# A change to a kernel

A Trainium2 kernel in raw Bass. Each change is traced through the code before it is run; then its result is given, and at the end why.

## The inputs

From the reference program:

~~~python
D_MODEL = 1024
BATCH = 1
SEQ = 256
DEPTH = 2
DEC_BATCH = 8
DEC_SEQ = 1
PAST_LEN = 1024
PAGE_SIZE = 128
N_POOL_LAYERS = (DEPTH + 1) // 2
N_NSA_LAYERS = DEPTH // 2
POOL_WINDOWS = (2, 4, 8, 16)
N_POOL_GROUPS = len(POOL_WINDOWS)
POOL_GROUP = D_MODEL // N_POOL_GROUPS
POOL_BUF = max(POOL_WINDOWS) - 1
N_HEADS = 16
HEAD_DIM = D_MODEL // N_HEADS
N_KV_HEADS = 4
GQA = N_HEADS // N_KV_HEADS
CMP_BLOCK = 32
SLC_BLOCK = 64
SLC_TOPK = 16
WINDOW = 512
Q_BLOCK = 64
N_BRANCH = 3
KV_W = N_KV_HEADS * HEAD_DIM
Q_W = N_HEADS * HEAD_DIM
NSA_IN_COLS = Q_W + 6 * KV_W + N_BRANCH * N_HEADS
FORCE_BONUS = 1000.0
D_FF = 3584
N_EXPERTS = 8
TOP_K = 2
EPS = 1e-6
NEG = -1e30
kernel_name = 'pool_nsa_hybrid_decode_step'
_drawn_inputs = setup_inputs
def setup_inputs(seed: int = 0) -> dict:
    key = jax.random.key(seed)
    k = jax.random.split(key, 24)
    f32 = jnp.float32
    n_pages = PAST_LEN // PAGE_SIZE
    n_used = DEC_BATCH * n_pages
    n_phys = n_used + n_used // 4
    win_buf = min(WINDOW, PAST_LEN)
    def nrm(kk, shape, s):
        return jax.random.normal(kk, shape, f32) * s
    page_table = jax.random.permutation(k[5], n_phys)[:n_used].astype(jnp.int32).reshape(DEC_BATCH, n_pages)
    return {
        'x_prompt': nrm(k[0], (BATCH, SEQ, D_MODEL), 1.0),
        'x_sample': nrm(k[1], (DEC_BATCH, DEC_SEQ, D_MODEL), 1.0),
        'state_pool': nrm(k[2], (N_POOL_LAYERS, DEC_BATCH, POOL_BUF, D_MODEL), 1.0),
        'cache_kv': nrm(k[3], (N_NSA_LAYERS, n_phys, PAGE_SIZE, 4, N_KV_HEADS, HEAD_DIM), 1.0),
        'state_win': nrm(k[4], (N_NSA_LAYERS, DEC_BATCH, win_buf, 2, N_KV_HEADS, HEAD_DIM), 1.0),
        'page_table': page_table,
        'norm_mix': 1.0 + nrm(k[6], (DEPTH, D_MODEL), 0.05),
        'w_pool': nrm(k[7], (N_POOL_LAYERS, N_POOL_GROUPS, POOL_GROUP, POOL_GROUP), POOL_GROUP ** -0.5),
        'pool_scale': 0.5 + nrm(k[8], (N_POOL_LAYERS, D_MODEL), 0.05),
        'w_nsa_in': nrm(k[9], (N_NSA_LAYERS, D_MODEL, NSA_IN_COLS), D_MODEL ** -0.5),
        'w_cmp_k': (1.0 + nrm(k[10], (N_NSA_LAYERS, CMP_BLOCK, N_KV_HEADS), 0.1)) / CMP_BLOCK,
        'w_cmp_v': (1.0 + nrm(k[11], (N_NSA_LAYERS, CMP_BLOCK, N_KV_HEADS), 0.1)) / CMP_BLOCK,
        'w_nsa_out': nrm(k[12], (N_NSA_LAYERS, Q_W, D_MODEL), Q_W ** -0.5),
        'norm_ffn': 1.0 + nrm(k[13], (DEPTH, D_MODEL), 0.05),
        'w_ffn_gate': nrm(k[14], (N_POOL_LAYERS, D_MODEL, D_FF), D_MODEL ** -0.5),
        'w_ffn_up': nrm(k[15], (N_POOL_LAYERS, D_MODEL, D_FF), D_MODEL ** -0.5),
        'w_ffn_down': nrm(k[16], (N_POOL_LAYERS, D_FF, D_MODEL), D_FF ** -0.5),
        'w_router': nrm(k[17], (N_NSA_LAYERS, D_MODEL, N_EXPERTS), D_MODEL ** -0.5),
        'w_moe_gate': nrm(k[18], (N_NSA_LAYERS, N_EXPERTS, D_MODEL, D_FF), D_MODEL ** -0.5),
        'w_moe_up': nrm(k[19], (N_NSA_LAYERS, N_EXPERTS, D_MODEL, D_FF), D_MODEL ** -0.5),
        'w_moe_down': nrm(k[20], (N_NSA_LAYERS, N_EXPERTS, D_FF, D_MODEL), D_FF ** -0.5),
        'norm_final': 1.0 + nrm(k[21], (D_MODEL,), 0.05),
    }
def setup_inputs(seed=0):
    import zlib
    import numpy as np
    out = dict(_drawn_inputs(seed))
    spreads = {}
    factors = {'w_cmp_k': 8.0, 'w_cmp_v': 6.163}
    for name, (base, spread) in spreads.items():
        noise = np.random.default_rng([zlib.crc32(name.encode()), seed]).standard_normal(out[name].shape)
        drawn = base * np.exp(spread * noise) if base else spread * noise
        out[name] = __import__('jax').numpy.asarray(drawn.astype(out[name].dtype))
    for name, factor in factors.items():
        out[name] = (out[name] * factor).astype(out[name].dtype)
    return out
~~~

## The kernel

This version passes the check below. Parts that the changes do not touch are left out, as marked.

~~~python
from contextlib import ExitStack
import numpy as np
import concourse.bass as bass
from concourse import mybir
F32 = mybir.dt.float32
I32 = mybir.dt.int32
ALU = mybir.AluOpType
ACT = mybir.ActivationFunctionType
AX = mybir.AxisListType.X
P = 128
D = 1024
NC = D // P
TP = 256
TS = 8
T = TP + TS
EPS = 1e-6
NEG = -1e30
POOL_WINDOWS = (2, 4, 8, 16)
POOL_BUF = 15
NH, NKV, GQA, HD = 16, 4, 4, 64
KVW = NKV * HD
QW = NH * HD
PAST = 1024
PAGE = 128
NPAGE = PAST // PAGE
CMP = 32
NCMP_P = TP // CMP
NCMP_D = PAST // CMP
SLC = 64
NSLC_D = PAST // SLC
WIN = 512
FORCE = 1000.0
SCALE = HD ** -0.5
DFF = 3584
NE = 8
FG = 512
NG = DFF // FG
FS = FG // P
NSLOT = 7
TILE = NC * FG
TT = T // 3
CT = 32
NT = 3
CAP = NT * CT
NTC = 3
MAXI = NE + 8
EXPERT_TILES = 3 * NG
USES_BEFORE = 4
LOOP0 = NE - 1
MOE_ORDER = [(0, 0), (1, 0)] + [x for g in range(1, NG) for x in ((0, g), (1, g), (2, g - 1))] + [(2, NG - 1)]
SLOPES = np.exp2(-8.0 * np.arange(1, NH + 1, dtype=np.float32) / NH).astype(np.float32)
# ... lines 52 to 69 left out
    kp, g, k2 = np.arange(2)[:, None, None], np.arange(4)[None, :, None], np.arange(2)[None, None, :]
# ... lines 71 to 91 left out
def const_columns():
    at, cols = 0, {}
    for name, a in constants().items():
        cols[name] = (at, a.shape[1])
        at += a.shape[1]
    return cols, at
class Steps:
    def __init__(self, eng, sem):
        self.eng, self.sem, self.n, self.per, self.it = eng, sem, 0, 0, None
    def __call__(self, ins):
        ins.then_inc(self.sem, 1)
        self.n += 1
    def settle(self):
        if self.it is None:
            self.eng.wait_ge(self.sem, self.n)
        else:
            self.eng.wait_ge(self.sem, self.it * self.per + self.n)
    def loop(self, it, per):
        self.it, self.per, self.start = it, per, self.n
    def end(self):
        assert self.n - self.start == self.per, (self.n - self.start, self.per)
        self.it = None
def bc(ap, axis, n):
    shape = list(ap.shape)
    shape.insert(axis, n)
    return ap.unsqueeze(axis).to_broadcast(shape)
def build(nc, x_prompt, x_sample, state_pool, cache_kv, state_win, page_table, norm_mix, w_pool, pool_scale,
# ... lines 119 to 123 left out
    with ctx:
        def sb(name, shape, dt=F32):
            return ctx.enter_context(nc.sbuf_tensor(name, shape, dt))
        def sem(name):
            return ctx.enter_context(nc.semaphore(name))
        mm = nc.tensor.matmul
        tr = nc.tensor.transpose
# ... lines 131 to 133 left out
        def K(name, rows=P):
            a, n = cols[name]
            return cst[0:rows, a:a + n]
# ... lines 137 to 153 left out
        AR = 15800
        arena = sb("arena", [P, AR])
        banks = ctx.enter_context(nc.psum_tensor("banks", [P, 8, 512], F32))
        def carve(base, *sizes):
            out, at = [], 0
            for n in sizes:
                out.append(base[:, at:at + n])
                at += n
            assert at <= base.shape[1], (at, base.shape)
            return out
# ... lines 164 to 185 left out
        KC_, VC_, KS_, VS_, KW_, VW_ = range(6)
# ... lines 187 to 198 left out
        KPART_SLOT = (5, 6, 0, 1, 2, 0)
        kpart = [ring[:, KPART_SLOT[p], :].rearrange("p (i c n) -> p i c n", i=4, c=4) for p in range(6)]
        V_BUF = (3, 5, 6, 1, 2, 0, 3, 1)
# ... lines 202 to 206 left out
        picked = arena[:, 4752:4752 + 512]
        cmp_rows = vcz_f.rearrange("p (m d) -> p m d", m=2 * TS)
        KT = kt_f.rearrange("p (s i t) -> p s i t", s=2, i=4)
        vcT = vcT_f.rearrange("p (b a n) -> p b a n", b=TS, a=2)
        kcT = kcT_f.rearrange("p (b a n) -> p b a n", b=TS, a=2)
        PR_f, PT_f = carve(ring[:, (Q_SLOT0 + 1) % NSLOT, :], 4 * 512, 4 * 512)
        odn = sc_w[:, 0:2 * KVW].rearrange("p (b n) -> p b n", b=2)
        PR = PR_f.rearrange("p (s r t) -> p s r t", s=4, r=2)
        PT = PT_f.rearrange("p (s t) -> p s t", s=4)
        pst = pst_f.rearrange("p (s n r) -> p s n r", s=4, n=4)
        NEG_MAX, SUM, INV_SUM, WEIGHT = range(4)
# ... lines 218 to 248 left out
        xt_ps, xt_act, xt_dve, st_ps, st_sb, vec_ps, vec_sb, wkT_ps, wkT_sb, wb_ready = (
            sem(n) for n in ("xt_ps", "xt_act", "xt_dve", "st_ps", "st_sb", "vec_ps", "vec_sb", "wkT_ps", "wkT_sb",
                             "wb_ready"))
        sq_ready, ms_ready, rms_ready, h_ready = (sem(n) for n in ("sq_ready", "ms_ready", "rms_ready", "h_ready"))
        po_ps, po_sb, pooled, mixed, pool_added = (sem(n) for n in ("po_ps", "po_sb", "pooled", "mixed", "pool_added"))
        gu_ps, silu_done, hid_done, down_ps, ffn_added = (sem(n) for n in (
            "gu_ps", "silu_done", "hid_done", "down_ps", "ffn_added"))
        proj_ps, proj_act, proj_dve, nat_ps, nat_act, nat_dve, gates_ps, gate_e, gates_ready = (sem(n) for n in (
            "proj_ps", "proj_act", "proj_dve", "nat_ps", "nat_act", "nat_dve", "gates_ps", "gate_e", "gates_ready"))
        qz_zero, qz_ready, cp_ready, vcp_ps, vcp_sb, rep_ps, vcz_ready, cs_ps, cs_in, cs_exp, cs_w, pcT_ps, pcT_sb = (
            sem(n) for n in ("qz_zero", "qz_ready", "cp_ready", "vcp_ps", "vcp_sb", "rep_ps", "vcz_ready", "cs_ps",
                             "cs_in", "cs_exp", "cs_w", "pcT_ps", "pcT_sb"))
        kt_ps, kt_act, kt_dve, sc_done, comp_ps, comp_read, picked_all, xc_ps, kc_sb, kc_used = (sem(n) for n in (
            "kt_ps", "kt_act", "kt_dve", "sc_done", "comp_ps", "comp_read", "picked_all", "xc_ps", "kc_sb", "kc_used"))
        dec_read, dec_max, dec_exp, imp_in, imp_ps, gd_ps, dprob = (sem(n) for n in (
            "dec_read", "dec_max", "dec_exp", "imp_in", "imp_ps", "gd_ps", "dprob"))
        ps_ps, ps_in, ps_max, ps_exp, pw_ready, pt_ps, pt_sb, pv_done, o_sb = (sem(n) for n in (
            "ps_ps", "ps_in", "ps_max", "ps_exp", "pw_ready", "pt_ps", "pt_sb", "pv_done", "o_sb"))
        vcn_ps, vcn_sb, pdt_ps, pdt_sb, od_ps, od_sb, wo_ps, wo_added = (sem(n) for n in (
            "vcn_ps", "vcn_sb", "pdt_ps", "pdt_sb", "od_ps", "od_sb", "wo_ps", "wo_added"))
        xn_ps, xn_act, xn_dve, lg_ps, top_gap, top_exp, sel_ready, pos_ps, table_ready = (sem(n) for n in (
            "xn_ps", "xn_act", "xn_dve", "lg_ps", "top_gap", "top_exp", "sel_ready", "pos_ps", "table_ready"))
        P_ready, G_ready, xe_ps, xe_sb, mgu_ps, msilu, mhid, mt_ps, mt_sb, mdn_ps = (sem(n) for n in (
            "P_ready", "G_ready", "xe_ps", "xe_sb", "mgu_ps", "msilu", "mhid", "mt_ps", "mt_sb", "mdn_ps"))
        gt_ps, gt_sb, yn_sb, so_ps, so_added, yt_ps, yt_act, yt_dve, y_stored = (sem(n) for n in (
            "gt_ps", "gt_sb", "yn_sb", "so_ps", "so_added", "yt_ps", "yt_act", "yt_dve",
            "y_stored"))
# ... lines 276 to 282 left out
        N_PROJ = 21
        ROUNDS = 12
        def slot_view(s, shape):
            if shape == "up":
                return ring[:, s, :].rearrange("p (c f) -> p c f", c=NC)
            return ring[:, s, :].rearrange("p (q n) -> p q n", q=FS)
        def extra(s):
            return 16 if s in (O_TILE0 % NSLOT, (O_TILE0 + 1) % NSLOT) else 0
        def wait_tile(eng, t):
            eng.wait_ge(tile_in[t % NSLOT], 16 * (t // NSLOT + 1) + (16 if t >= O_TILE0 else 0))
        def wait_expert_tile(eng, i, j):
            s, u = j % NSLOT, j // NSLOT
            eng.wait_ge(tile_in[s], i * (16 * 3) + (16 * (USES_BEFORE + u + 1) + extra(s)))
        def ffn_tile(wg, wu, wd, j):
            g, kind = divmod(j, 3)
            if kind < 2:
                w = (wg, wu)[kind]
                return w.rearrange("(c p) f -> p c f", p=P)[:, :, g * FG:(g + 1) * FG], "up"
            return wd.rearrange("(q p) n -> p q n", p=P)[:, g * FS:(g + 1) * FS, :], "down"
        def part_value(p):
            return 16 * (4 if p == 2 else 8 if p == 5 else 16)
        def vb_value(b):
            return 16 * 9 * (1 + (V_BUF[b] in V_BUF[:b]))
        GCOL = QW + 6 * KVW
# ... lines 307 to 309 left out
        def _(sp):
# ... lines 311 to 317 left out
            for g in range(4):
                sp.dma_start(wpool[:, g], w_pool[0, g].rearrange("(c p) e -> p c e", p=P)).then_inc(wpool_in, 16)
            def load_pages(b, half, dst, c0, c1, done):
                for n in range(4):
                    at = b * NPAGE + half * 4 + n
                    pid = sp.value_load(pages[0:1, at:at + 1], min_val=0, max_val=cache_kv.shape[1] - 1)
                    src = cache_kv[0, bass.ds(pid, 1)].rearrange("o t s k d -> (o t) (s k d)")
                    sp.dma_start(dst[:, n], src[:, c0:c1]).then_inc(done, 16)
            def key_part(p):
                for i in range(4):
                    b = 2 * i + p // 3
                    if p % 3 < 2:
                        load_pages(b, p % 3, kpart[p][:, i], 2 * KVW, 3 * KVW, kp_in[KPART_SLOT[p]])
                    else:
                        sp.dma_start(kpart[p][:, i], state_win[0, b, :, 0].rearrange("(c p) k d -> p c (k d)", p=P)
                                     ).then_inc(kp_in[KPART_SLOT[p]], 16)
            def values(b):
                buf, done = vbuf[b], vb_in[V_BUF[b]]
                for half in range(2):
                    load_pages(b, half, buf[:, half * 1024:(half + 1) * 1024].rearrange("p (n c) -> p n c", n=4),
                               3 * KVW, 4 * KVW, done)
                sp.dma_start(buf[:, 2048:3072].rearrange("p (c n) -> p c n", c=4),
                             state_win[0, b, :, 1].rearrange("(c p) k d -> p c (k d)", p=P)).then_inc(done, 16)
            def out_tile(n):
                t = O_TILE0 + n
                for k2 in range(2):
                    r0 = (2 * n + k2) * GQA * HD
                    sp.dma_start(slot_view(t % NSLOT, "down")[HD * k2:HD * (k2 + 1)],
                                 w_nsa_out[0, r0:r0 + GQA * HD].rearrange("(g d) n -> d g n", d=HD)
                                 ).then_inc(tile_in[t % NSLOT], 16)
            for t in range(EXPERT_TILES + 5):
# ... lines 349 to 374 left out
                if NSLOT <= t < NSLOT + 2 * TS:
# ... lines 376 to 380 left out
                    if m >= 3:
                        sp.wait_ge(comp_ps, m - 2)
                    load_pages(m // 2, m % 2, stage[m % 3], 0, 2 * KVW, stage_in[m % 3])
            sp.wait_ge(gu_ps, FS * NG)
# ... lines 385 to 391 left out
            values(0)
            sp.wait_ge(kt_ps, 8 * 3)
            key_part(5)
            for b in range(1, 6):
                sp.wait_ge(kt_ps, 8 * (1, 2, 4, 5, 6)[b - 1])
                values(b)
            sp.wait_ge(od_ps, 1)
# ... lines 399 to 404 left out
            def expert_tile(i, j, weights):
                s = j % NSLOT
                if j >= NSLOT:
                    kind, g = MOE_ORDER[j - NSLOT]
                    sp.wait_ge((mgu_ps, mgu_ps, mdn_ps)[kind], i * NG + (g + 1))
                elif not isinstance(i, int) or i > 0:
                    kind, g = MOE_ORDER[j + 2 * NSLOT]
                    sp.wait_ge((mgu_ps, mgu_ps, mdn_ps)[kind], (i - 1) * NG + (g + 1))
                kind, g = MOE_ORDER[j]
                src, shape = ffn_tile(*weights, 3 * g + kind)
                sp.dma_start(slot_view(s, shape), src).then_inc(tile_in[s], 16)
# ... lines 416 to 424 left out
            def dyn(w, e):
                return w[0, bass.ds(e, 1)].rearrange("o a b -> (o a) b")
# ... lines 427 to 447 left out
        def _(gp):
# ... lines 449 to 462 left out
            gp.memset(kcz_f, 0.0).then_inc(qz_zero, 1)
            gp.wait_ge(nat_act, 5)
            gp.wait_ge(nat_dve, 4)
            for j in range(2):
                rows = slice(j * P, (j + 1) * P)
# ... lines 468 to 476 left out
        def _(pe):
            def norm_sums(k):
                for c in range(NC):
                    pe.wait_ge(sq_ready, NC * k + c + 1)
                    last = mm(banks[:, 0, 0:T], ones, sq[:, c], start=(c == 0), stop=(c == NC - 1))
                last.then_inc(ms_ready, 1)
            def h_chunk(k, c):
                pe.wait_ge(h_ready, NC * k + c + 1)
            def keep_clock(n, bank):
                for _ in range(n):
                    mm(banks[:, bank, :], ones, cst[:, 0:512], start=True, stop=True)
# ... lines 488 to 490 left out
            for c in range(NC):
                for j in range(2):
                    tr(banks[:, c, j * P:(j + 1) * P], x_nat[:, j, c * P:(c + 1) * P], ident)
                tr(banks[:, c, TP:T], xs_nat[0:TS, c * P:(c + 1) * P], ident[0:TS, 0:TS]).then_inc(xt_ps, 1)
            pe.wait_ge(vecs_in, 6 * 16)
            pe.wait_ge(xt_dve, 3)
            tr(banks[:, 2, 0:48], vec_rows[:, :], ident[0:48, 0:48]).then_inc(vec_ps, 1)
            norm_sums(0)
            n_state = TS * POOL_BUF
# ... lines 500 to 528 left out
            def compress_half(m):
                pe.wait_ge(stage_in[m % 3], 64 * (m // 3 + 1))
                if m == 0:
                    pe.wait_ge(wb_ready, 1)
                else:
                    pe.wait_ge(comp_read, m)
                for n in range(4):
                    last = mm(banks[32 * n:32 * (n + 1), 7, :], wb[:, :, :].rearrange("p q x -> p (q x)"), stage[m % 3][:, n],
                              start=True, stop=True)
                last.then_inc(comp_ps, 1)
            def dense_up(g):
                for s in range(FS):
# ... lines 541 to 619 left out
            for w in range(9):
# ... lines 621 to 624 left out
                if w >= 4:
                    pe.wait_ge(nat_dve if w % 2 else nat_act, (w - 4) // 2 + 1)
                for c in range(4):
                    last = tr(banks[0:rows, 4 + w % 4, c * P:(c + 1) * P], zkv[:, 4 * quad + c, j * P:j * P + rows],
                              ident)
                last.then_inc(nat_ps, 1)
            pe.wait_ge(proj_act, 11)
            pe.wait_ge(nat_dve, 3)
            for j in range(3):
                rows = P if j < 2 else TS
                last = tr(banks[0:rows, 5, 48 * j:48 * (j + 1)], gz[0:48, j * P:j * P + rows], ident[0:48, 0:48])
            last.then_inc(gates_ps, 1)
            pe.wait_ge(proj_act, 10)
            pe.wait_ge(proj_dve, 10)
            mm(banks[:, 2, 0:KVW], K("blk_of", NCMP_P), vcn_p[0:NCMP_P, :], start=True, stop=True).then_inc(rep_ps, 1)
            pe.wait_ge(picked_all, 1)
            pe.wait_ge(nat_act, 5)
            pe.wait_ge(nat_dve, 4)
            for b in range(TS):
                last = tr(banks[:, 6 + b // 4, P * (b % 4):P * (b % 4 + 1)],
                          cmp_rows[:, 2 * b:2 * b + 2].rearrange("p m d -> p (m d)"), ident)
                if b % 4 == 3:
                    last.then_inc(xc_ps, 1)
            pe.wait_ge(qz_ready, 1)
            for r, kind in enumerate((KS_, KW_)):
                for a in range(2):
                    mm(banks[:, 3, TS * r:TS * (r + 1)], qa[:, a], zkv[:, 2 * kind + a, TP:T],
                       start=(r == 0 and a == 0), stop=(a == 1), skip_group_check=True)
            pe.wait_ge(nat_act, 5)
            pe.wait_ge(gate_e, 1)
            def prompt_compressed():
                for a in range(2):
                    for g in range(GQA):
                        for i in range(2):
                            at = 256 + ((a * GQA + g) * 2 + i) * 2 * NCMP_P
                            last = mm(banks[:, 3, at:at + 2 * NCMP_P], qT[:, a, g, i * P:(i + 1) * P],
                                      kcz[:, a].rearrange("p k n -> p (k n)"), start=True, stop=True)
                last.then_inc(cs_ps, 1)
            def compressed_scores():
                pe.wait_ge(kc_sb, 16)
                for j in range(2):
                    for a in range(2):
                        for i in range(4):
                            b, rows = 2 * i + j, slice(32 * i, 32 * (i + 1))
                            last = mm(banks[rows, 3, 32:32 + NCMP_D], qz[:, a, b, rows], kcT[:, b, a],
                                      start=False, stop=(j == 1 and a == 1), skip_group_check=True)
                last.then_inc(kc_used, 1)
            def key_round(r):
                p, a = divmod(r, 2)
                if a == 0:
                    pe.wait_ge(kp_in[KPART_SLOT[p]], part_value(p))
                for i in range(4):
                    if r:
                        pe.wait_ge(kt_dve if i % 2 else kt_act, 2 * (r - 1) + i // 2 + 1)
                    for c in range(4):
                        last = tr(banks[:, 4 + i, P * c:P * (c + 1)], kpart[p][:, i, c, P * a:P * (a + 1)], ident)
                    last.then_inc(kt_ps, 1)
            def score_round(r):
                p, a = divmod(r, 2)
                j, piece = divmod(p, 3)
                pe.wait_ge(kt_act, 2 * (r + 1))
                pe.wait_ge(kt_dve, 2 * (r + 1))
                if r == 4:
                    pe.wait_ge(vcz_ready, 2)
                for i in range(4):
                    rows = slice(32 * i, 32 * (i + 1))
                    last = mm(banks[rows, piece, :], qz[:, a, 2 * i + j, rows], KT[:, r % 2, i], start=(j == 0 and a == 0),
                              stop=(j == 1 and a == 1), skip_group_check=True)
                last.then_inc(sc_done, 1)
            pe.wait_ge(nat_act, 4)
            pe.wait_ge(nat_dve, 4)
            compressed_scores()
            prompt_compressed()
            for r in range(ROUNDS):
                key_round(r)
                if r:
                    score_round(r - 1)
            score_round(ROUNDS - 1)
            pe.wait_ge(cs_w, 1)
            for i in range(2):
                last = tr(banks[:, 7, P * i:P * (i + 1)], pcp_f[:, P * i:P * (i + 1)], ident)
            last.then_inc(pcT_ps, 1)
            pe.wait_ge(gates_ready, 1)
            mm(banks[:, 6, 64:112], K("spread_b", TS), gn[0:TS, 2, :], start=True, stop=True).then_inc(gd_ps, 1)
            pe.wait_ge(dec_read, 1)
# ... lines 710 to 717 left out
            def where(pair):
                m, i = divmod(pair, 2)
                a, g = divmod(m, GQA)
                return m, a, g, i
            def prompt_scores(pair):
                m, a, g, i = where(pair)
                for r, kind in enumerate((KS_, KW_)):
                    for k2 in range(2):
                        if pair and r == 0:
                            pe.wait_ge(ps_in, 2 * pair - 1 + k2)
                        half = slice(HD * k2, HD * (k2 + 1))
                        last = mm(banks[:, 4 + k2, 256 * r:256 * r + P * (i + 1)], qT[half, a, g, i * P:(i + 1) * P],
                                  zkv[half, 2 * kind + a, 0:P * (i + 1)], start=True, stop=True)
                        if r == 1:
                            last.then_inc(ps_ps, 1)
            def prompt_transposes(pair):
                m, a, g, i = where(pair)
                for k2 in range(2):
                    n = 2 * pair + k2
                    pe.wait_ge(pw_ready, n + 1)
                    if pair:
                        pe.wait_ge(pt_sb, n - 1)
                    for r in range(2):
                        for t in range(i + 1):
                            at = (r * (i + 1) + t) * P
                            last = tr(banks[:, 2 + k2, at:at + P], PR[:, n % 4, r, t * P:(t + 1) * P], ident)
                    last.then_inc(pt_ps, 1)
# ... lines 745 to 783 left out
            def decode_outputs(pair):
                for b in (2 * pair, 2 * pair + 1):
                    pe.wait_ge(od_nat, 2 * pair + 2)
                    for a in range(2):
                        at = KVW + 32 * (b % 2) + NH * a
                        last = tr(banks[:, 6 + pair % 2, at:at + NH], odn[0:NH, b % 2, P * a:P * (a + 1)], ident[0:NH, 0:NH])
                    last.then_inc(odt_ps, 1)
# ... lines 791 to 855 left out
            def gather():
                for c in range(NC):
                    for j in range(NTC):
                        last = mm(banks[:, 1 + 2 * (c // 4), (c % 4) * CAP:(c % 4 + 1) * CAP],
                                  xn[0:TT, j, c * P:(c + 1) * P], Pm[0:TT, j, :], start=(j == 0), stop=(j == NTC - 1))
                last.then_inc(xe_ps, 1)
# ... lines 862 to 870 left out
            def gate_at(k):
                q = (k + 2) % 4
                return slice(CT * q, CT * (q + 1)), slice(256 * (k // 4), 256 * (k // 4 + 1))
            def up_at(k):
                q = k % 4
                return slice(CT * q, CT * (q + 1)), slice(256 * (k // 4), 256 * (k // 4 + 1))
# ... lines 877 to 899 left out
            def item_turn(i, first, g):
                pe.wait_ge(mhid, i * (2 * NG) + 2 * (g + 1))
                if g == 0 and not first:
                    pe.wait_ge(so_added, i * NC + 5)
                for f in range(2):
                    tr(banks[:, 6 + g % 2, P * f:P * (f + 1)], mhn[:, g % 2, P * f:P * (f + 1)], ident)
                for f in range(2):
                    last = tr(banks[:, 6 + g % 2, 256 + 64 * f:256 + 64 * (f + 1)],
                              mhn[0:64, g % 2, 256 + P * f:256 + P * (f + 1)], ident[0:64, 0:64])
                last.then_inc(mt_ps, 1)
            def hidden(g, q, t):
                h, f = divmod(q, 2)
                at = P * f + CT * (2 * t + h) if t < 2 else 256 + 64 * f + CT * h
                return mh[:, g % 2, at:at + CT]
# ... lines 914 to 928 left out
            OUT_BANKS = (6, 7, 1, 3)
            def scatter(i):
                pe.wait_ge(gt_sb, i + 1)
                pe.wait_ge(yn_sb, i * 6 + 6)
                for c in range(NC):
                    if c >= 4:
                        pe.wait_ge(so_added, i * NC + (NC + c - 3))
                    mm(banks[:, OUT_BANKS[c % 4], 0:T], ynat[0:CAP, c * P:(c + 1) * P], GT[0:CAP, :],
                       start=True, stop=True).then_inc(so_ps, 1)
# ... lines 938 to 968 left out
        def _(act):
            fn = nc.scalar.activation
            def norm(k, added=None, base=0):
                for c in range(NC):
                    if added is None:
                        act.wait_ge(xt_act if c % 2 else xt_dve, c // 2 + 1)
                    else:
                        act.wait_ge(added, base + (c + 1))
                    fn(sq[:, c], xT[:, c], ACT.Square).then_inc(sq_ready, 1)
                act.wait_ge(ms_ready, k + 1)
                fn(rms[:, :], banks[:, 0, 0:T], ACT.Sqrt, bias=eps[:, 0:1], scale=1.0 / D).then_inc(rms_ready, 1)
            for c in range(1, NC, 2):
                act.wait_ge(xt_ps, c + 1)
                nc.scalar.copy(xT[:, c], banks[:, c, 0:T]).then_inc(xt_act, 1)
            act.wait_ge(eps_ready, 1)
            norm(0)
            for hf in range(2):
                act.wait_ge(st_ps, hf + 1)
                nc.scalar.copy(stT_f[:, 480 * hf:480 * (hf + 1)], banks[:, 1 + 2 * hf, 0:480]).then_inc(st_sb, 1)
            for hf in range(2):
                act.wait_ge(po_ps, hf + 1)
                nc.scalar.copy(pool_out[0:POOL_BUF + TS, 512 * hf:512 * (hf + 1)],
                               banks[0:POOL_BUF + TS, 5 + hf, :]).then_inc(po_sb, 1)
            norm(1, pool_added)
            for u in range(FS * NG):
# ... lines 994 to 998 left out
            for n in range(0, N_PROJ, 2):
                act.wait_ge(proj_ps, n + 1)
                if n < 12:
                    nc.scalar.copy(zkv[:, n], banks[:, n % 4, 0:T]).then_inc(proj_act, 1)
                elif n < 20:
                    nc.scalar.mul(qT[:, (n - 12) // GQA, (n - 12) % GQA], banks[:, n % 4, 0:T], SCALE).then_inc(proj_act, 1)
                else:
                    nc.scalar.copy(gz[0:48, :], banks[0:48, n % 4, 0:T]).then_inc(proj_act, 1)
            for w in range(0, 9, 2):
                act.wait_ge(nat_ps, w + 1)
                j, quad = divmod(w, 3)
                dst = kvn[:, j, 512 * quad:512 * (quad + 1)] if j < 2 else kvs[0:TS, 512 * quad:512 * (quad + 1)]
                nc.scalar.copy(dst, banks[0:(P if j < 2 else TS), 4 + w % 4, :]).then_inc(nat_act, 1)
            act.wait_ge(gates_ps, 1)
            fn(gn[:, 0:2], banks[:, 5, 0:96].rearrange("p (j n) -> p j n", j=2), ACT.Exp, scale=-1.0)
            fn(gn[0:TS, 2], banks[0:TS, 5, 96:144], ACT.Exp, scale=-1.0).then_inc(gate_e, 1)
            for r in range(ROUNDS):
                for i in (0, 2):
                    act.wait_ge(kt_ps, 4 * r + i + 1)
                    if r >= 2:
                        act.wait_ge(sc_done, r - 1)
                    nc.scalar.copy(KT[:, r % 2, i], banks[:, 4 + i, :]).then_inc(kt_act, 1)
                if r == 4:
                    act.wait_ge(cs_in, 1)
                    fn(pcp_f, pcp_f, ACT.Exp).then_inc(cs_exp, 1)
            act.wait_ge(pcT_ps, 1)
            nc.scalar.copy(pcT, banks[:, 7, 0:TP]).then_inc(pcT_sb, 1)
            act.wait_ge(dec_max, 1)
            fn(sc_c, sc_c, ACT.Exp, bias=sm[:, 0:1], accum_out=sm[:, 3:4]).then_inc(dec_exp, 1)
# ... lines 1028 to 1034 left out
            for q, dst in enumerate((PsT_f[:, 0:512], PsT_f[:, 512:1024], PwT_f)):
                act.wait_ge(pdt_ps, q + 1)
                nc.scalar.copy(dst, banks[:, q, :]).then_inc(pdt_sb, 1)
            act.wait_ge(pdt_ps, 4)
            nc.scalar.copy(PcT[0:NCMP_D, :], banks[0:NCMP_D, 3, 0:P]).then_inc(pdt_sb, 1)
            nc.scalar.copy(PnT_f[0:TS, :], banks[0:TS, 3, P:3 * P]).then_inc(pdt_sb, 1)
            for p in range(18):
                if p < 16:
# ... lines 1043 to 1049 left out
                if 1 <= p < 17:
                    width = 2 * P * ((p - 1) % 2 + 1)
                    for q in (2 * p - 2, 2 * p - 1):
                        act.wait_ge(pt_ps, q + 1)
                        if q >= 4:
                            act.wait_ge(pv_done, q - 3)
                        nc.scalar.copy(PT[:, q % 4, 0:width], banks[:, 2 + q % 2, 0:width]).then_inc(pt_sb, 1)
                if p >= 4 and p % 4 == 0:
                    for b in (p // 2 - 2, p // 2 - 1):
                        rows = slice(32 * (b % 2), 32 * (b % 2) + NH)
                        act.wait_ge(od_ps, b + 1)
                        if b >= 2:
                            act.wait_ge(odt_ps, b - 1)
                        nc.scalar.copy(odn[0:NH, b % 2, :], banks[rows, 6 + (b // 2) % 2, 0:KVW]).then_inc(od_nat, 1)
            norm(3, wo_added)
            for w in range(0, 6, 2):
                act.wait_ge(xn_ps, w + 1)
                nc.scalar.copy(xn[0:TT, w // 2, 0:512], banks[0:TT, w, :]).then_inc(xn_act, 1)
            act.wait_ge(top_gap, 1)
            fn(one[0:TT, 6:9], one[0:TT, 6:9], ACT.Exp).then_inc(top_exp, 1)
            def xe_copies():
                for hf in range(2):
                    nc.scalar.copy(xe[:, 4 * hf:4 * hf + 4].rearrange("p c s -> p (c s)"),
                                   banks[:, 1 + 2 * hf, 0:4 * CAP]).then_inc(xe_sb, 1)
            act.wait_ge(table_ready, 1)
            count = act.value_load(n_items[0:1, 0:1], min_val=NE, max_val=MAXI)
            act.wait_ge(xe_ps, 1)
            xe_copies()
            def turned(i, first, g):
                act.wait_ge(mt_ps, i * NG + (g + 1))
                if g >= 2:
                    act.wait_ge(mdn_ps, i * NG + (g - 1))
                elif g == 0 and not first:
                    act.wait_ge(mdn_ps, i * NG)
                nc.scalar.copy(mh[:, g % 2], banks[:, 6 + g % 2, 0:FS * CAP]).then_inc(mt_sb, 1)
            def item(i, first):
                for g in range(NG):
# ... lines 1087 to 1097 left out
                for hf in range(2):
                    nc.scalar.copy(ynat[0:64, 512 * hf:512 * (hf + 1)], banks[64 * hf:64 * (hf + 1), 4, :]).then_inc(yn_sb, 1)
                for h in range(4):
                    q = (h + 2) % 4
                    nc.scalar.copy(ynat[64:96, 256 * h:256 * (h + 1)], banks[CT * q:CT * (q + 1), 5, 0:256]).then_inc(yn_sb, 1)
            for i in range(LOOP0):
                item(i, i == 0)
# ... lines 1105 to 1107 left out
            for w in range(0, 6, 2):
                act.wait_ge(yt_ps, w // 2 + 1)
                rows = P if w < 4 else TS
                nc.scalar.copy(yout[0:rows, w // 2, 0:512], banks[0:rows, w, :]).then_inc(yt_act, 1)
        @block.vector
        def _(dve):
            V = nc.vector
            tt, ts, stt, red = V.tensor_tensor, V.tensor_scalar, V.scalar_tensor_tensor, V.tensor_reduce
            step = Steps(dve, dve_steps)
            def norm(k, v):
                dve.wait_ge(rms_ready, k + 1)
                step(V.reciprocal(rstd[:, :], rms[:, :]))
                step.settle()
                for c in range(NC):
                    stt(hT[:, c], xT[:, c], vecT[:, v, c:c + 1], rstd[:, :], ALU.mult, ALU.mult).then_inc(h_ready, 1)
# ... lines 1123 to 1161 left out
            def dense_adds(g):
                for d in range(NC):
                    u = NC * g + d
                    dve.wait_ge(down_ps, u + 1)
                    if g:
                        dve.wait_ge(ffn_added, u - NC + 1)
                    tt(xT[:, d], banks[:, 4 + u % 3, 0:T], xT[:, d], ALU.add).then_inc(ffn_added, 1)
            def pick_own(m):
                dve.wait_ge(comp_ps, m + 1)
                tt(picked.rearrange("p (x d) -> p x d", x=8), banks[:, 7, :].rearrange("p (x d) -> p x d", x=8),
                   bc(K("own_sk"), 2, HD), ALU.mult).then_inc(comp_read, 1)
                dve.wait_ge(comp_read, m + 1)
                step(red(cmp_rows[:, m], picked.rearrange("p (x d) -> p d x", x=8), AX, ALU.add))
                step.settle()
            for g in range(NG + 1):
                if g == 1:
                    dve.wait_ge(wkT_ps, 1)
                    V.tensor_copy(wkT[:, :, :, :].rearrange("p a s c -> p (a s c)"), banks[:, 4, 0:128]).then_inc(wkT_sb, 1)
                    tt(wb[:, :, :], bc(wn[:, :, :].rearrange("p s k -> p (s k)"), 1, 4), bc(K("quarter"), 2, 8), ALU.mult
                       ).then_inc(wb_ready, 1)
                if g < NG:
                    for s in range(FS):
                        u = FS * g + s
# ... lines 1185 to 1187 left out
                        if g >= 2 and s == 0:
                            dve.wait_ge(down_ps, NC * (g - 1))
                        tt(hid[:, g % 2, s], sg[:, u % 2], banks[:, 2 + u % 2, 0:T], ALU.mult).then_inc(hid_done, 1)
                    if g >= 2:
                        pick_own(3 * g - 4)
                if g:
                    dense_adds(g - 1)
                    if g < NG:
                        pick_own(3 * g - 3)
            V.tensor_copy(picked[:, 0:1], picked[:, 0:1]).then_inc(picked_all, 1)
            dve.wait_ge(ffn_added, NC * NG)
            norm(2, V_MIX1)
            def order_queries(q):
                wait_tile(dve, Q_TILE0 + q)
                src = slot_view(Q_SLOT0 + q, "up").rearrange("p c (k g d) -> p c k g d", k=2, g=GQA)
                dst = wq[q].rearrange("p (c g k d) -> p c g k d", c=NC, g=GQA, k=2)
                if q:
                    dve.wait_ge(wq_ready, 2)
                for k2 in range(2):
                    V.tensor_copy(dst[:, :, :, k2, :], src[:, :, k2]).then_inc(wq_ready, 1)
            dve.wait_ge(qz_zero, 3)
            def compress_prompt():
# ... lines 1210 to 1238 left out
            for w in range(1, 9, 2):
                dve.wait_ge(nat_ps, w + 1)
                j, quad = divmod(w, 3)
                dst = kvn[:, j, 512 * quad:512 * (quad + 1)] if j < 2 else kvs[0:TS, 512 * quad:512 * (quad + 1)]
                V.tensor_copy(dst, banks[0:(P if j < 2 else TS), 4 + w % 4, :]).then_inc(nat_dve, 1)
            dve.wait_ge(proj_act, 10)
            dve.wait_ge(proj_dve, 10)
# ... lines 1246 to 1262 left out
            def compressed_softmax():
                dve.wait_ge(cs_ps, 1)
                for i in range(2):
                    for a in range(2):
                        pcv, cbv = (v.rearrange("p (i a k g n) -> p i a k g n", i=2, a=2, k=2, g=GQA)[:, i, a]
                                    for v in (pcp_f, K("cmp_bias")))
                        bkv = banks[:, 3, 256:512].rearrange("p (a g i k n) -> p a i k g n", a=2, g=GQA, i=2, k=2)[:, a, i]
                        step(tt(pcv, bkv, cbv, ALU.add))
                step.settle()
                step(red(spread[:, 0:32], pc3, AX, ALU.max))
                step.settle()
                tt(pc3, pc3, bc(spread[:, 0:32], 2, NCMP_P), ALU.subtract).then_inc(cs_in, 1)
            def repeat_values():
                dve.wait_ge(rep_ps, 1)
                for a in range(2):
                    src = bc(banks[:, 2, P * a:P * (a + 1)].rearrange("p (k d) -> p k d", k=2), 1, GQA)
                    mask = bc(K("head_of")[:, 8 * a:8 * (a + 1)].rearrange("p (g k) -> p g k", g=GQA), 3, HD)
                    tt(vcz[:, 4 * a:4 * (a + 1)].rearrange("p g (k d) -> p g k d", k=2), src, mask, ALU.mult
                       ).then_inc(vcz_ready, 1)
            def compressed_weights():
# ... lines 1283 to 1285 left out
                step.settle()
                step(red(spread[:, 0:32], pc3, AX, ALU.add))
                step.settle()
                step(ts(spread[:, 0:32], spread[:, 0:32], 1e-30, None, ALU.max))
                step.settle()
                step(V.reciprocal(spread[:, 32:64], spread[:, 0:32]))
                step.settle()
                step(tt(spread[:, 0:32].rearrange("p (i h) -> p i h", i=2),
                        spread[:, 32:64].rearrange("p (i h) -> p i h", i=2), gn[:, 0:2, 0:NH], ALU.mult))
                step.settle()
                tt(pc3, pc3, bc(spread[:, 0:32], 2, NCMP_P), ALU.mult).then_inc(cs_w, 1)
            def compressed_columns():
                for q in range(2):
                    dve.wait_ge(xc_ps, q + 1)
                    for hf in range(2):
                        v = banks[HD * hf:HD * (hf + 1), 6 + q, :].rearrange("p (b n s a k) -> p b a n s k", b=4, n=16, s=2, a=2)
                        for k2 in range(2):
                            for dst, s in ((kcT, 0), (vcT, 1)):
                                for b in range(4):
                                    last = V.tensor_copy(dst[HD * k2:HD * (k2 + 1), 4 * q + b, :, 16 * hf:16 * (hf + 1)],
                                                         v[:, b, :, :, s, k2])
                                last.then_inc(kc_sb, 1)
            compressed_columns()
            repeat_values()
            for r in range(ROUNDS):
                for i in (1, 3):
                    dve.wait_ge(kt_ps, 4 * r + i + 1)
                    if r >= 2:
                        dve.wait_ge(sc_done, r - 1)
                    V.tensor_copy(KT[:, r % 2, i], banks[:, 4 + i, :]).then_inc(kt_dve, 1)
                if r == 1:
                    compressed_softmax()
                if r == 6:
                    compressed_weights()
            def head(n):
                m, r = divmod(n, 4)
                a, g = divmod(m, GQA)
                i, k2 = divmod(r, 2)
                return (2 * a + k2) * GQA + g, i
            def prompt_max(n):
                hd, i = head(n)
                width = P * (i + 1)
                dve.wait_ge(ps_ps, n + 1)
                if n >= 4:
                    dve.wait_ge(pt_ps, n - 3)
                stt(PR[:, n % 4, :, 0:width], bc(K("dist_p")[:, TP - width:TP], 1, 2), float(SLOPES[hd]),
                    banks[:, 4 + n % 2, :].rearrange("p (r t) -> p r t", r=2)[:, :, 0:width], ALU.mult, ALU.add
                    ).then_inc(ps_in, 1)
                dve.wait_ge(ps_in, n + 1)
                red(pst[:, n % 4, NEG_MAX], PR[:, n % 4, :, 0:width], AX, ALU.max, negate=True).then_inc(ps_max, 1)
            dve.wait_ge(sc_done, ROUNDS)
            dve.wait_ge(kc_used, 1)
            slope = K("slope")
            for hf in range(2):
# ... lines 1340 to 1350 left out
            dve.wait_ge(dec_read, 1)
            red(sm[:, 0:1], sc_c, AX, ALU.max, negate=True).then_inc(dec_max, 1)
            dve.wait_ge(gd_ps, 1)
            step(tt(gd, banks[:, 6, 64:112].rearrange("p (r h) -> p r h", r=3), bc(K("is_head"), 1, 3), ALU.mult))
# ... lines 1355 to 1362 left out
            step.settle()
            red(sm16[:, 0:NSLC_D], sc_c.rearrange("p (j r) -> p j r", r=SLC // CMP), AX, ALU.add).then_inc(imp_in, 1)
            dve.wait_ge(imp_ps, 1)
            step(tt(sm16[:, 16:32], banks[:, 6, 0:NSLC_D], K("forced"), ALU.add))
# ... lines 1367 to 1378 left out
            step(red(sm[:, 1:2], sc_s, AX, ALU.max, negate=True))
            red(sm[:, 2:3], sc_w, AX, ALU.max, negate=True).then_inc(dec_max, 1)
            prompt_max(0)
            prompt_max(1)
# ... lines 1383 to 1393 left out
            def prompt_weights(n):
                hd, i = head(n)
                width = P * (i + 1)
                o = n % 4
                dve.wait_ge(ps_exp, n + 1)
                step(V.reciprocal(pst[:, o, INV_SUM], pst[:, o, SUM]))
                step.settle()
                step(tt(pst[:, o, WEIGHT], pst[:, o, INV_SUM],
                        gn[:, i, NH:3 * NH].rearrange("p (r h) -> p r h", r=2)[:, :, hd], ALU.mult))
                step.settle()
                tt(PR[:, o, :, 0:width], PR[:, o, :, 0:width], bc(pst[:, o, WEIGHT], 2, width), ALU.mult
                   ).then_inc(pw_ready, 1)
# ... lines 1406 to 1431 left out
            R = slice(0, TT)
# ... lines 1433 to 1497 left out
            def code_of(i):
                return dve.value_load(items[0:1, i:i + 1] if isinstance(i, int) else items[0:1, bass.ds(i, 1)],
                                      min_val=0, max_val=3 * NE - 1)
            def places(code):
                for j in range(NTC):
                    last = ts(Pm[R, j], K("iota_s", TT), posc[R, j, bass.ds(code, 1)], None, ALU.is_equal)
                last.then_inc(P_ready, 1)
            places(code_of(0))
            def weighted_places(code):
                for j in range(NTC):
                    last = ts(Gm[R, j], K("iota_s", TT), posc[R, j, bass.ds(code, 1)],
                              gxc[R, j, bass.ds(code, 1)], ALU.is_equal, ALU.mult)
                last.then_inc(G_ready, 1)
            def scattered(i):
                for c in range(NC):
                    dve.wait_ge(so_ps, i * NC + (NC + c + 1))
                    tt(xT[:, c], banks[:, (6, 7, 1, 3)[c % 4], 0:T], xT[:, c], ALU.add).then_inc(so_added, 1)
# ... lines 1515 to 1541 left out
INPUTS = ["x_prompt", "x_sample", "state_pool", "cache_kv", "state_win", "page_table", "norm_mix", "w_pool",
          "pool_scale", "w_nsa_in", "w_cmp_k", "w_cmp_v", "w_nsa_out", "norm_ffn", "w_ffn_gate", "w_ffn_up",
          "w_ffn_down", "w_router", "w_moe_gate", "w_moe_up", "w_moe_down", "norm_final"]
OUTPUTS = [(1, TP, D), (TS, 1, D), (1, 1, POOL_BUF, D), (1, TS, POOL_BUF, D), (1, 1, TP, 4, NKV, HD),
           (1, TS, 1, 4, NKV, HD), (1, 1, TP, 2, NKV, HD), (1, TS, WIN, 2, NKV, HD)]
def kernel(**inputs):
# ... lines 1548 to 1551 left out
    for name in INPUTS:
        a = np.ascontiguousarray(inputs[name])
        arrays["in_" + name] = a
        args.append(nc.dram_tensor("in_" + name, a.shape, mybir.dt.from_np(a.dtype), kind="ExternalInput").ap())
    table = np.concatenate(list(constants().values()), axis=1)
    arrays["in_consts"] = table
    args.append(nc.dram_tensor("in_consts", table.shape, F32, kind="ExternalInput").ap())
    for i, shape in enumerate(OUTPUTS):
        args.append(nc.dram_tensor(f"out_{i}", shape, F32, kind="ExternalOutput").ap())
# ... lines 1561 to 1564 left out
~~~

## The check

Each version is built for the chip and then run in the instruction-level simulator with its race detector on. The run must end, and the outputs must be finite and agree with the reference within bounds. A version can fail by a data race, a semaphore race, a deadlock, NaN or inf, wrong values, a read of memory that it has not written, or a refusal by the build. The simulator fills memory that was never written with NaN and refuses most reads of bytes that still belong to an earlier tile.

## Change 1, to the kernel above

~~~diff
--- before.py
+++ after.py
@@ -258,8 +258,8 @@
         qz_zero, qz_ready, cp_ready, vcp_ps, vcp_sb, rep_ps, vcz_ready, cs_ps, cs_in, cs_exp, cs_w, pcT_ps, pcT_sb = (
             sem(n) for n in ("qz_zero", "qz_ready", "cp_ready", "vcp_ps", "vcp_sb", "rep_ps", "vcz_ready", "cs_ps",
                              "cs_in", "cs_exp", "cs_w", "pcT_ps", "pcT_sb"))
-        kt_ps, kt_act, kt_dve, sc_done, comp_ps, comp_read, picked_all, xc_ps, kc_sb, kc_used = (sem(n) for n in (
-            "kt_ps", "kt_act", "kt_dve", "sc_done", "comp_ps", "comp_read", "picked_all", "xc_ps", "kc_sb", "kc_used"))
+        kt_ps, kt_act, kt_dve, sc_done, comp_ps, comp_read, picked_all, xc_ps, kc_sb, vc_sb, kc_used = (sem(n) for n in (
+            "kt_ps", "kt_act", "kt_dve", "sc_done", "comp_ps", "comp_read", "picked_all", "xc_ps", "kc_sb", "vc_sb", "kc_used"))
         dec_read, dec_max, dec_exp, imp_in, imp_ps, gd_ps, dprob = (sem(n) for n in (
             "dec_read", "dec_max", "dec_exp", "imp_in", "imp_ps", "gd_ps", "dprob"))
         ps_ps, ps_in, ps_max, ps_exp, pw_ready, pt_ps, pt_sb, pv_done, o_sb = (sem(n) for n in (
@@ -637,11 +637,9 @@
             pe.wait_ge(proj_act, 10)
             pe.wait_ge(proj_dve, 10)
             mm(banks[:, 2, 0:KVW], K("blk_of", NCMP_P), vcn_p[0:NCMP_P, :], start=True, stop=True).then_inc(rep_ps, 1)
-            pe.wait_ge(picked_all, 1)
-            pe.wait_ge(nat_act, 5)
-            pe.wait_ge(nat_dve, 4)
+            pe.wait_ge(picked_all, 2 * TS)
             for b in range(TS):
-                last = tr(banks[:, 6 + b // 4, P * (b % 4):P * (b % 4 + 1)],
+                last = tr(banks[:, b // 4, P * (b % 4):P * (b % 4 + 1)],
                           cmp_rows[:, 2 * b:2 * b + 2].rearrange("p m d -> p (m d)"), ident)
                 if b % 4 == 3:
                     last.then_inc(xc_ps, 1)
@@ -661,7 +659,7 @@
                                       kcz[:, a].rearrange("p k n -> p (k n)"), start=True, stop=True)
                 last.then_inc(cs_ps, 1)
             def compressed_scores():
-                pe.wait_ge(kc_sb, 16)
+                pe.wait_ge(kc_sb, 8)
                 for j in range(2):
                     for a in range(2):
                         for i in range(4):
@@ -684,6 +682,8 @@
                 j, piece = divmod(p, 3)
                 pe.wait_ge(kt_act, 2 * (r + 1))
                 pe.wait_ge(kt_dve, 2 * (r + 1))
+                if r == 0:
+                    pe.wait_ge(vc_sb, 8)
                 if r == 4:
                     pe.wait_ge(vcz_ready, 2)
                 for i in range(4):
@@ -693,11 +693,12 @@
                 last.then_inc(sc_done, 1)
             pe.wait_ge(nat_act, 4)
             pe.wait_ge(nat_dve, 4)
-            compressed_scores()
             prompt_compressed()
             for r in range(ROUNDS):
                 key_round(r)
-                if r:
+                if r == 0:
+                    compressed_scores()
+                else:
                     score_round(r - 1)
             score_round(ROUNDS - 1)
             pe.wait_ge(cs_w, 1)
@@ -1012,6 +1013,13 @@
             act.wait_ge(gates_ps, 1)
             fn(gn[:, 0:2], banks[:, 5, 0:96].rearrange("p (j n) -> p j n", j=2), ACT.Exp, scale=-1.0)
             fn(gn[0:TS, 2], banks[0:TS, 5, 96:144], ACT.Exp, scale=-1.0).then_inc(gate_e, 1)
+            for q in range(2):
+                act.wait_ge(xc_ps, q + 1)
+                for hf in range(2):
+                    v = banks[HD * hf:HD * (hf + 1), q, :].rearrange("p (b n s a k) -> p b a n s k", b=4, n=16, s=2, a=2)
+                    for k2 in range(2):
+                        nc.scalar.copy(vcT[HD * k2:HD * (k2 + 1), 4 * q:4 * q + 4, :, 16 * hf:16 * (hf + 1)],
+                                       v[:, :, :, :, 1, k2]).then_inc(vc_sb, 1)
             for r in range(ROUNDS):
                 for i in (0, 2):
                     act.wait_ge(kt_ps, 4 * r + i + 1)
@@ -1168,11 +1176,12 @@
                     tt(xT[:, d], banks[:, 4 + u % 3, 0:T], xT[:, d], ALU.add).then_inc(ffn_added, 1)
             def pick_own(m):
                 dve.wait_ge(comp_ps, m + 1)
+                if m:
+                    dve.wait_ge(picked_all, m)
                 tt(picked.rearrange("p (x d) -> p x d", x=8), banks[:, 7, :].rearrange("p (x d) -> p x d", x=8),
                    bc(K("own_sk"), 2, HD), ALU.mult).then_inc(comp_read, 1)
                 dve.wait_ge(comp_read, m + 1)
-                step(red(cmp_rows[:, m], picked.rearrange("p (x d) -> p d x", x=8), AX, ALU.add))
-                step.settle()
+                red(cmp_rows[:, m], picked.rearrange("p (x d) -> p d x", x=8), AX, ALU.add).then_inc(picked_all, 1)
             for g in range(NG + 1):
                 if g == 1:
                     dve.wait_ge(wkT_ps, 1)
@@ -1194,7 +1203,6 @@
                     dense_adds(g - 1)
                     if g < NG:
                         pick_own(3 * g - 3)
-            V.tensor_copy(picked[:, 0:1], picked[:, 0:1]).then_inc(picked_all, 1)
             dve.wait_ge(ffn_added, NC * NG)
             norm(2, V_MIX1)
             def order_queries(q):
@@ -1298,13 +1306,10 @@
                 for q in range(2):
                     dve.wait_ge(xc_ps, q + 1)
                     for hf in range(2):
-                        v = banks[HD * hf:HD * (hf + 1), 6 + q, :].rearrange("p (b n s a k) -> p b a n s k", b=4, n=16, s=2, a=2)
+                        v = banks[HD * hf:HD * (hf + 1), q, :].rearrange("p (b n s a k) -> p b a n s k", b=4, n=16, s=2, a=2)
                         for k2 in range(2):
-                            for dst, s in ((kcT, 0), (vcT, 1)):
-                                for b in range(4):
-                                    last = V.tensor_copy(dst[HD * k2:HD * (k2 + 1), 4 * q + b, :, 16 * hf:16 * (hf + 1)],
-                                                         v[:, b, :, :, s, k2])
-                                last.then_inc(kc_sb, 1)
+                            V.tensor_copy(kcT[HD * k2:HD * (k2 + 1), 4 * q:4 * q + 4, :, 16 * hf:16 * (hf + 1)],
+                                          v[:, :, :, :, 0, k2]).then_inc(kc_sb, 1)
             compressed_columns()
             repeat_values()
             for r in range(ROUNDS):
~~~

### Trace

1. The hunks, in order.
- H1: new semaphore `vc_sb`.
- H2 (PE): waits `picked_all >= 2*TS = 16` instead of `>= 1`. Drops `nat_act >= 5` and `nat_dve >= 4`. The `cmp_rows` transposes move from banks 6, 7 to banks 0, 1.
- H3 (PE): `compressed_scores` waits `kc_sb >= 8`.
- H4 (PE): `score_round(0)` waits `vc_sb >= 8`.
- H5 (PE): `compressed_scores` moves behind `prompt_compressed` and `key_round(0)`. Both write bank 3.
- H6 (ACT): new copies from banks 0, 1 (`s = 1`) into `vcT`, each incrementing `vc_sb`.
- H7 (DVE): `pick_own` waits `picked_all >= m`. Its reduce increments `picked_all` in place of `step`/`settle`.
- H8 (DVE): the self-copy of `picked` that raised `picked_all` is removed.
- H9 (DVE): `compressed_columns` reads banks 0, 1, copies only `kcT` (`s = 0`), one copy for four `b`.

2. Does `picked_all` reach 16? The printed calls are `pick_own(3*g-4)` for g = 2..6 (m = 2, 5, 8, 11, 14) and `pick_own(3*g-3)` for g = 1..6 (m = 0, 3, 6, 9, 12, 15). That is 11 calls. The missing m = 1, 4, 7, 10, 13 equal 3g-5 for g = 2..6, and lines 1185 to 1187 inside the `s` loop are left out. The printed code needs them: `compress_half(m)` waits `comp_read >= m`, and `pick_own(2)` waits `comp_read >= 3`, which its own increment only reaches if m = 0 and m = 1 came before. So the passing code makes 16 calls in order of m. With one increment per reduce, the total is 16 = 2*TS. The counts agree.

3. `picked` reuse. Call m writes `picked` after `picked_all >= m`, meaning reduce m-1 has completed: m = 1 waits 1, m = 8 waits 8, m = 15 waits 15. The reduce waits `comp_read >= m+1` for its own producer. All increments come from DVE instructions that these waits serialise, so no other increment can fill the count. The `Steps` counter counts itself, and the later `settle` values shrink with it. Closed by `dve.wait_ge(picked_all, m)`.

4. Are banks 0, 1 free when the transposes write them? Their earlier readers are the projection copies `banks[:, n % 4, 0:T]`. Bank 0 holds even n (0, 4, ..., 20), read by ACT, and `pe.wait_ge(proj_act, 11)` stands before the gate transposes and covers n = 20. Bank 1 holds odd n, and `pe.wait_ge(proj_dve, 10)` stands directly above the hunk. The dropped waits guarded banks 6, 7 against the `nat` copies. `nat_act >= 5` still stands before `gate_e`, and `nat_act >= 4`, `nat_dve >= 4` stand before `prompt_compressed`, ahead of `key_round(0)` writing banks 4 to 7. Those lines close the removal.

5. Who reads banks 0, 1 afterwards? PE: b = 0..3 write bank 0 and the fourth raises `xc_ps` to 1. b = 4..7 write bank 1 and raise it to 2.
- DVE, q = 0: `dve.wait_ge(xc_ps, 1)`, then reads `banks[0:64, 0, :]` (hf = 0) and `banks[64:128, 0, :]` (hf = 1), elements `s = 0`.
- ACT, q = 0: `act.wait_ge(xc_ps, 1)`, then reads the same partitions of bank 0, elements `s = 1`.
- q = 1: both wait `xc_ps >= 2` and read bank 1 in the same way.

Does any line order the ACT reads against the DVE reads? Before its copies ACT waits on `nat_ps`, `gates_ps` and `xc_ps`, all raised by PE. `gates_ps` carries `nat_dve >= 3`, which precedes `compressed_columns` in DVE's stream and so says nothing about it. The new ACT block has no wait on `kc_sb`. On the DVE side, `compressed_columns` waits only on `xc_ps`. The last printed waits before it are `proj_act >= 10` and `proj_dve >= 10`, earlier than the new ACT copies. Lines 1246 to 1262 are left out, but the diff does not touch them and `vc_sb` is new, so they cannot wait on it. A wait there on `gate_e` would cover ACT's work only through the gate exponentials, which come before the copies. The two engines are released by the same increment onto the same bank and the same quadrants (0 and 1 for hf = 0, 2 and 3 for hf = 1).

The Trainium skill, "PSUM — Partial Sum Buffer", states that two different engines on one bank and quadrant at once raise a collision error. It includes a ScalarE read against a VectorE read, and disjoint columns do not help. The passing code avoided this: DVE alone read the `cmp_rows` transposes in banks 6, 7, and in the `kt` copies ACT and DVE take different banks (ACT i = 0, 2, DVE i = 1, 3). The suspicion does not close. Bank 0 and bank 1 each have unordered ACT and DVE access.

6. Operand legality of the new copies. With strides b = 128, n = 8, s = 4, a = 2, k = 1, `v[:, :, :, :, s, k2]` has shape [64, 4, 2, 16] with steps 128, 2, 8, which do not merge: three free dims. The destination `kcT[.., 4q:4q+4, :, 16hf:16hf+16]` is also [64, 4, 2, 16]. The Trainium skill, "SBUF — State Buffer", describes operands in a 4-D tensor layout with partitions from dim 0 alone, which these respect. Start partitions are 0 or 64, the dtype is fp32, and there is one PSUM input. Whether ACT accepts three free dims, and an output start partition different from its input's, is not stated there. The kernel's `ynat` copies shift partitions on ACT, which lowers but does not remove a small chance of refusal.

7. Counts. `kc_sb`: 2 q × 2 hf × 2 k2 = 8, matching the wait. `vc_sb`: also 8. `score_round(0)` has piece 0 and writes bank 0 with `start=True`. It follows `kc_sb >= 8` (in `compressed_scores`, earlier on PE) and `vc_sb >= 8`, so both readers are done. Bank 1 is written at r = 2, later still. `vcT` readers on PE come after `score_round(0)`; they lie in left-out lines.

8. Bank 3 accumulation. `compressed_scores` uses `start=False` on columns 32:64. The order is now the `qa` matmuls (first with start), then `prompt_compressed` (start on each, which clears the bank's bits), then `key_round(0)` on banks 4 to 7. Columns 32:64 still have clear bits, so j = 0, a = 0 overwrites and the rest add. No start on bank 3 falls inside the group. The values are unchanged.

9. Bank 3 timing. DVE's `compressed_softmax` reads bank 3 at r == 1 after `cs_ps >= 1`, and `compressed_scores` now writes bank 3 after `cs_ps` is raised. DVE first waits `kt_ps >= 6` and `>= 8` in round 1. Those increments come from `key_round(1)` transposes, issued after `compressed_scores`. The Trainium skill, "TensorE: Matmul & The Clock Gate", states that matmuls complete in program order. The wait `kt_ps >= 4*r+i+1` therefore orders the read after the write.

10. Deadlock? PE's `key_round(0)` needs only `kp_in`. `kc_sb` needs `xc_ps`, which is raised earlier. ACT's copies come after `gate_e` is raised and before its `kt` copies, and they need only `xc_ps`. No cycle forms.

11. Weighing. Counts, accumulation and bank reuse close at named lines. The fault of step 5 is unordered on every schedule and both engines start on one increment. A build refusal of the ACT access pattern would come earlier, but nothing printed shows one. The forecast is a PSUM bank conflict between the new ACT copies into `vcT` and DVE's copies into `kcT` on banks 0 and 1. A pass would need the detector to let two readers of one bank through.

Verdict before the run: it fails with a data race (chance of passing: 17 in 100).

### Result

The version failed with a data race.

~~~text
PsumBankConflict: PSUM bank conflict (core 0): DVE READ(banks) and the earlier Activation READ(banks) both use PSUM bank 0, partitions 0-31, and nothing orders them: the earlier instruction is Activation instruction #83 and engine DVE is only synchronized with Activation instructions through #81.
Prior Instruction I-15358 : ACT TensorCopy out=[dt.float32@ring_set+1850880:[[28672, 64], [32, 8], [1, 16]]] in=[dt.float32@banks_set+5:[[4096, 64], [128, 4], [2, 2], [8, 16]]]  update:S[vc_sb]++1
Current Instruction I-16730 : DVE TensorCopy wait:S[xc_ps]>=1 out=[dt.float32@ring_set+15360:[[28672, 64], [32, 8], [1, 16]]] in=[dt.float32@banks_set:[[4096, 64], [128, 4], [2, 2], [8, 16]]]  update:S[kc_sb]++1
~~~

## Trying a fix

Step 5 found it: Activation #83 (I-15358, `vc_sb`) and DVE's I-16730 (`kc_sb`) both read bank 0, partitions 0-31, while DVE knows Activation only through #81. Bank 1 has the same gap. ACT must wait for DVE's four copies per bank.

~~~diff
--- before.py
+++ after.py
@@ -1016,4 +1016,5 @@
             for q in range(2):
                 act.wait_ge(xc_ps, q + 1)
+                act.wait_ge(kc_sb, 4 * (q + 1))
                 for hf in range(2):
                     v = banks[HD * hf:HD * (hf + 1), q, :].rearrange("p (b n s a k) -> p b a n s k", b=4, n=16, s=2, a=2)
~~~

Each `q` gives four `kc_sb` increments, so ACT waits for 4 and then 8, past DVE's last read of that bank. DVE's later increments follow the counted ones. DVE needs `xc_ps` there, and nothing printed makes it need ACT's later work, so no cycle shows. The remaining risk is the left-out lines, which may use banks 0 and 1 or the ring space of `vcT`, and a fault hidden by the first. Chance of passing: 85 in 100.

The patched version passed the check.

The pass confirms the cause: each ACT copy now follows DVE's four `kcT` copies from the same bank. The wait cures the fault and keeps the change's split by element. It gives up the overlap of the two engines on one bank; ACT on bank 0 may still overlap DVE on bank 1. Bank 1's own conflict was never reported, and the patched version was not run on a chip. No other place to mend shows in the printed lines.

## Why change 1 failed

The rule comes from the Trainium skill, "PSUM — Partial Sum Buffer": two different engines that access one bank and quadrant at once collide, read against read and disjoint columns included. A wait on the producer's `xc_ps` orders each reader behind PE, not the readers between themselves. Before the change DVE alone copied the `cmp_rows` transposes out of banks 6 and 7, so the two reads did not come from two different engines.

On a chip (not run), the page gives status 1004 and wrong read data when the accesses overlap.

The trace in hindsight. Step 5 decided it, and it holds. In step 1, "Both write bank 3" holds of `compressed_scores` and `prompt_compressed` only; `key_round(0)` writes banks 4 to 7, as step 8 says. The results settle the doubt of step 6, since the build accepted the ACT copy, and that of step 11, since the detector rejects these two unordered readers of one bank. Step 2 inferred five `pick_own` calls in left-out lines; step 4 took the odd-`n` readers to be DVE from `proj_dve`; steps 5 and 7 leaned on left-out DVE waits and `vcT` readers. The patched version keeps the `picked_all` waits, the moved `compressed_scores` and both counts of step 7, and the added wait forms no deadlock.

To carry over. When the evacuation of PSUM is divided between ScalarE and VectorE, list bank and quadrant for each engine's reads. A split by columns or interleaved elements within one bank, behind one shared producer semaphore, leaves both engines on one bank and quadrant, and that semaphore gives no order between them. Give each engine its own bank or quadrant, or make one wait for the other.
